# A change to a kernel

A Trainium2 kernel in raw Bass. Each change is traced through the code before it is run; then its result is given, and at the end why.

## The inputs

From the reference program:

~~~python
D_MODEL = 1024
BATCH = 1
SEQ = 1024
DEPTH = 1
DEC_BATCH = 8
DEC_SEQ = 8
PAST_LEN = 8192
PAGE_SIZE = 128
D_MIX = D_MODEL
D_S5 = D_MIX // 2
D_LRU = D_MIX - D_S5
S5_GROUP = 16
S5_GROUPS = D_S5 // S5_GROUP
S5_STATE = 64
LRU_HEADS = 8
LRU_HEAD_DIM = D_LRU // LRU_HEADS
CONV_W = 4
LRU_C = 8.0
N_MEM = 256
XA_HEADS = 4
XA_HEAD_DIM = D_MODEL // XA_HEADS
N_EXPERT_GROUPS = 4
EXPERTS_PER_GROUP = 8
N_EXPERTS = N_EXPERT_GROUPS * EXPERTS_PER_GROUP
TOP_K_IN_GROUP = 2
D_FF_EXPERT = D_MODEL // 4
EPS = 1e-6
kernel_name = "hymba_s5_rglru_hiermoe_step"
~~~

The reference program's inputs, by name, type and shape:

~~~text
x_prompt: float32 [1, 1024, 1024]
x_sample: float32 [8, 8, 1024]
mem_prompt: float32 [1, 256, 1024]
cache_mem_k: float32 [1, 8, 256, 4, 256]
cache_mem_v: float32 [1, 8, 256, 4, 256]
state_s5_re: float32 [1, 8, 32, 64]
state_s5_im: float32 [1, 8, 32, 64]
state_lru_h: float32 [1, 8, 512]
state_lru_conv: float32 [1, 8, 3, 512]
g_mix: float32 [1, 1024]
w_in: float32 [1, 1024, 1536]
s5_lam_re: float32 [1, 32, 64]
s5_lam_im: float32 [1, 32, 64]
s5_log_dt: float32 [1, 32]
s5_b_re: float32 [1, 32, 64, 16]
s5_b_im: float32 [1, 32, 64, 16]
s5_c_re: float32 [1, 32, 16, 64]
s5_c_im: float32 [1, 32, 16, 64]
s5_d: float32 [1, 32, 16]
s5_w_glu: float32 [1, 512, 512]
s5_b_glu: float32 [1, 512]
lru_conv_w: float32 [1, 4, 512]
lru_conv_b: float32 [1, 512]
lru_w_a: float32 [1, 8, 64, 64]
lru_b_a: float32 [1, 8, 64]
lru_w_x: float32 [1, 8, 64, 64]
lru_b_x: float32 [1, 8, 64]
lru_lam: float32 [1, 512]
w_out: float32 [1, 1024, 1024]
g_xa: float32 [1, 1024]
g_mem: float32 [1, 1024]
xa_w_q: float32 [1, 1024, 1024]
xa_w_k: float32 [1, 1024, 1024]
xa_w_v: float32 [1, 1024, 1024]
xa_w_o: float32 [1, 1024, 1024]
g_moe: float32 [1, 1024]
moe_w_group: float32 [1, 1024, 4]
moe_w_expert: float32 [1, 1024, 32]
moe_w_gate: float32 [1, 32, 1024, 256]
moe_w_up: float32 [1, 32, 1024, 256]
moe_w_down: float32 [1, 32, 256, 1024]
g_final: float32 [1024]
~~~

## The kernel

This version passes the check below. Parts that the changes do not touch are left out, as marked.

~~~python
import math
from contextlib import ExitStack
import concourse.bass as bass
from concourse import mybir
D = 1024
P = 128
KD = D // P
SEQ = 1024
NB, DS = 8, 8
TOK = SEQ + NB * DS
NT = (TOK + P - 1) // P
ROWS = [min(P, TOK - i * P) for i in range(NT)]
CHUNKS = [(0, 512), (512, 512), (1024, TOK - 1024)]
DH = 512
CT = DH // P
GRP, GC, GN = 32, 16, 64
GP = GRP // 2
L = 8
CK = SEQ // L
CS = CK + NB
NM = 256
MT = NM // P
# ... lines 23 to 32 left out
COL, _at = {}, 0
for _n, _k in VECS:
    COL[_n] = _at
    _at += _k
NVEC = _at
SEMS = """x_in0 x_in1 x_in2 par_in lam_in bnat_in state_in gate_w_in win_in0 win_in1
wkv_in0 wkv_in1 wkv_in2 glu_in u_out u_in y_out y_in klag_out t_in
tp_full tp_free ta_full ta_free ma_full ma_free md_full md_free
# ... lines 41 to 47 stand in the diff
x_go xw_in xg_in xt_full xt_free xgu_full xsilu_ok xprod_ok xht_full xhtm_ok xd_full xya_ok xyd_ok xy_st
f_in0 f_in1 f_in2 gf_in f_sum f_std f_out f_st0 f_st1 f_st2 fin_x"""
def hybrid_layer(nc, I, O, W):
    f32, i32, u32 = mybir.dt.float32, mybir.dt.int32, mybir.dt.uint32
    ALU, ACT, AX = mybir.AluOpType, mybir.ActivationFunctionType, mybir.AxisListType
    MUL, ADD, SUB = ALU.mult, ALU.add, ALU.subtract
    ctx = ExitStack()
    with ctx:
        def sb(name, shape, dt=f32):
            return ctx.enter_context(nc.sbuf_tensor(name, shape, dt))
        sem = {n: ctx.enter_context(nc.semaphore(n)) for n in SEMS.split()}
        bank = [ctx.enter_context(nc.psum_tensor(f"bank{b}", [P, 512], f32)) for b in range(8)]
        ident = sb("ident", [P, P])
        par = sb("par", [P, 232])
# ... lines 62 to 64 left out
        m4sp, m8sp, spt = sb("m4sp", [P, 4]), sb("m8sp", [P, 4]), sb("spt", [P, 24])
# ... lines 66 to 71 left out
        lh = sb("lh", [P, 1 + NB, CT])
        lc = sb("lc", [P, 1 + NB, 3, CT])
        rank_a = sb("arena", [P, 50960])
        def reg(at, *shape):
            n = 1
            for s in shape:
                n *= s
            ap = rank_a[:, at:at + n]
            if len(shape) == 1:
                return ap
            names = "abcdef"[:len(shape)]
            return ap.rearrange(f"p ({' '.join(names)}) -> p {' '.join(names)}", **dict(zip(names, shape)))
        R_KT, R_V, R_HT, R_UT, R_GL, R_XL = 0, 2048, 4096, 12800, 17152, 21504
        R_H, R_G, R_WR, R_TMP = 25964, 30572, 34668, 42860
        kt, vv = reg(R_KT, KD, NM), reg(R_V, MT, D)
        ht = reg(R_HT, KD, TOK)
        ut, gl = reg(R_UT, CT, TOK), reg(R_GL, CT, TOK)
        XLW = 3 + SEQ + NB * (3 + DS)
        xl = reg(R_XL, CT, XLW)
        hmat = reg(R_H, 2, GP, L + 1, GC)
        gmat = reg(R_G, GP, 2, P)
        tmat = reg(R_G, GRP, P)
# ... lines 94 to 104 left out
        GH = 8
        gnat = reg(R_GL, 2, GH, L, GC)
        gtmp = reg(R_GL + 2048, GH, L, GC)
        htmp = reg(R_GL + 2048, GH, L + 1, GC)
# ... lines 109 to 122 stand in the diff
            def __init__(self):
                self.n = -1
            def next(self):
                self.n += 1
                return self.n
        TP, TA, MA, MD = (0, 1), (6, 7), (2, 3), (4, 5)
        stin = [q16[:, 0, :], q16[:, 1, :]]
        xl_t = reg(R_HT + 8448, 2 * P)
        s5_t = reg(R_WR + 2048, 4, P)
# ... lines 132 to 138 stand in the diff
        HT_READY = [tile_fills(5), tile_fills(9), tile_fills(10)]
        G_TP0 = tile_fills(10) + 4
# ... lines 141 to 147 left out
        Y_TA0 = 8
# ... lines 149 to 198 left out
        def _(sp):
            for name, rows in VECS:
                sp.dma_start(parin[COL[name]:COL[name] + rows, :], I[name]).then_inc(sem["par_in"], 16)
            sp.dma_start(cstin[0:NB * 3 * CT, :], I["state_lru_conv"]).then_inc(sem["par_in"], 16)
            def load_x(n):
                if n >= 3:
                    sp.wait_ge(sem["tp_full"], tile_fills(n - 3))
# ... lines 206 to 209 left out
            for q, (w, half) in enumerate([("wk", 0), ("wk", 1), ("wv", 0)]):
                sp.dma_start(wkv[q][:, :, :], I[w][:, half * 512:half * 512 + 512].rearrange("(k p) n -> p k n", p=P)).then_inc(sem[f"wkv_in{q}"], 16)
# ... lines 212 to 215 left out
            for ri in range(2):
                sp.dma_start(bnat[:, ri, :, :], I["b"][ri]).then_inc(sem["bnat_in"], 16)
                for j in range(4):
                    for l in range(2):
                        sp.dma_start(craw[:, ri, j, 64 * l:64 * l + 64], I["c"][ri][j * P:j * P + P, :]).then_inc(sem["bnat_in"], 16)
            for s, c0 in ((0, DH), (1, 0)):
                sp.dma_start(win[s][:, :, :], I["w_in"][:, c0:c0 + 512].rearrange("(k p) n -> p k n", p=P)).then_inc(sem[f"win_in{s}"], 16)
            sp.wait_ge(sem["ma_full"], 2)
            sp.dma_start(wkv[0][:, :, :], I["wv"][:, 512:1024].rearrange("(k p) n -> p k n", p=P)).then_inc(sem["wkv_in0"], 16)
            for n in range(5, NT + MT):
                load_x(n)
# ... lines 227 to 250 stand in the diff
            sp.dma_start(O["lru_h_s"], ends[4:36, 0:P]).then_inc(sem["small_out"], 16)
            sp.dma_start(O["lru_c_p"], ends[0:12, P:2 * P]).then_inc(sem["small_out"], 16)
            sp.dma_start(O["lru_c_s"], ends[12:108, P:2 * P]).then_inc(sem["small_out"], 16)
            sp.wait_ge(sem["small_ok"], 3)
# ... lines 255 to 266 stand in the diff
            for g in range(2):
                sp.dma_start(xres[:, 4 * g:4 * g + 4, :], I["x"][512 * g:512 * g + 512, :].rearrange("(i p) d -> p i d", p=P)).then_inc(sem[f"x_res{g}"], 16)
            sp.dma_start(xres[0:ROWS[8], 8, :], I["x"][SEQ:TOK, :]).then_inc(sem["x_res2"], 16)
            sp.wait_ge(sem["small_out"], 128)
            sp.dma_start(wq[:, :, :], I["w_q"].rearrange("(k p) n -> p k n", p=P)).then_inc(sem["wq_in"], 16)
            sp.dma_start(wr[:, :, 0:NG], I["w_group"].rearrange("(k p) n -> p k n", p=P)).then_inc(sem["wr_in"], 16)
            sp.dma_start(wr[:, :, NG:], I["w_expert"].rearrange("(k p) n -> p k n", p=P)).then_inc(sem["wr_in"], 16)
            sp.wait_ge(sem["md_full"], 2 * NT)
            sp.dma_start(wo[:, :, :], I["w_o"].rearrange("(k p) n -> p k n", p=P)).then_inc(sem["wo_in"], 16)
            sp.wait_ge(sem["ma_full"], MA_Q)
            for b in range(NB):
                if b >= 2:
                    sp.wait_ge(sem["ma_full"], MA_PV + 16 + b - 1)
                for j, w in enumerate(("ck", "cv")):
                    sp.dma_start(cache[b % 2][:, j, :, :], I[w][b * NM:b * NM + NM, :].rearrange("(m p) d -> p m d", p=P)).then_inc(sem[f"cache_in{b % 2}"], 16)
# ... lines 282 to 290 left out
            sp.wait_ge(sem["ma_full"], MA_PV + 16 + NB)
            sp.wait_ge(sem["ma_free"], MA_PV + 16 + NB)
            for e in range(3):
                load_expert(e, ew[e], sem[f"ew_in{e}"])
            for i in range(NT):
                sp.wait_ge(sem["xn2_ok"], NT + i + 1)
                sp.dma_start(W["xn"][i * P:i * P + ROWS[i], :], xns[i % 2][0:ROWS[i], :]).then_inc(sem[f"xn2_st{i % 2}"], 16)
# ... lines 298 to 311 left out
            sp.dma_start(gfin[:, :], I["g_final"].to_broadcast([P, D])).then_inc(sem["gf_in"], 16)
            sp.wait_ge(sem["fin_x"], 1)
            for i in range(NT + 2):
                if i < NT:
# ... lines 316 to 318 left out
                    for c in range(2):
                        sp.dma_start(fy[i % 3][0:r, c, :], W["moe"][c * TOK + i * P:c * TOK + i * P + r, :]).then_inc(sem[f"f_in{i % 3}"], 16)
                if i >= 2:
                    o = i - 2
                    sp.wait_ge(sem["f_out"], o + 1)
                    dst = O["y_p"][o * P:o * P + P, :] if o < 8 else O["y_s"]
# ... lines 325 to 331 stand in the diff
            pool.wait_ge(sem["pool_own"], 1)
            nc.gpsimd.affine_select(out=ident[:, :], in_=ident[:, :], compare_op=ALU.not_equal, fill=1.0, base=0,
# ... lines 334 to 337 left out
            nc.gpsimd.memset(par[:, 104:136], 0.0).then_inc(sem["ident_ok"], 1)
            pool.wait_ge(sem["par_ok"], 1)
            for ri in range(2):
# ... lines 341 to 349 stand in the diff
            nc.gpsimd.memset(tri[:, :], 1.0).then_inc(sem["pool_own"], 1)
            nc.gpsimd.iota(iota[:, :], pattern=[[1, P]], base=0, channel_multiplier=0, allow_small_or_imprecise_dtypes=True).then_inc(sem["pool_own"], 1)
            nc.gpsimd.iota(val[:, :, :], pattern=[[P, NT], [TOK, 2]], base=1, channel_multiplier=1, allow_small_or_imprecise_dtypes=True).then_inc(sem["pool_own"], 1)
# ... lines 353 to 358 left out
            pool.wait_ge(sem["ma_full"], MA_PV + 16 + NB)
# ... lines 360 to 368 left out
            def fetch(slot, b, done):
                nc.gpsimd.indirect_dma_start(out=xg[b][:, :], out_offset=None, in_=W["xn"],
                                             in_offset=bass.IndirectOffsetOnAxis(ap=idxg[:, slot:slot + 1], axis=0),
                                             bounds_check=TOK - 1, oob_is_err=False).then_inc(sem[done], 16)
            def store(slot, b, done):
                nc.gpsimd.indirect_dma_start(out=W["moe"], out_offset=bass.IndirectOffsetOnAxis(ap=idxs[:, slot:slot + 1], axis=0),
                                             in_=yst[b % 2][:, :], in_offset=None,
                                             bounds_check=2 * TOK - 1, oob_is_err=False).then_inc(sem[done], 16)
# ... lines 377 to 402 left out
        def _(pe):
            tp, ta, ma, md = Count(), Count(), Count(), Count()
            def claim(ring, count, free):
                n = count.next()
                if n >= 2:
                    pe.wait_ge(sem[free], n - 1)
                return bank[ring[n % 2]]
# ... lines 410 to 423 left out
            def memory(q):
                pe.wait_ge(sem[f"wkv_in{q % 3}"], 16 * (q // 3 + 1))
                for m in range(MT):
# ... lines 427 to 429 left out
                    last.then_inc(sem["ma_full"], 1)
            for n in range(5):
                norm_t(n)
            pe.wait_ge(sem["tp_free"], 5)
            memory(0)
            memory(1)
            for m in range(MT):
                pe.wait_ge(sem["ma_free"], 4)
# ... lines 438 to 445 left out
            memory(2)
# ... lines 447 to 455 stand in the diff
                        b = claim(MA, ma, "ma_free")
                        for k in range(KD):
                            last = nc.tensor.matmul(b[:, 0:w], win[slot][:, k, m * P:m * P + P], ht[:, k, c0:c0 + w], start=k == 0, stop=k == KD - 1)
                        last.then_inc(sem["ma_full"], 1)
# ... lines 460 to 477 left out
            for h in range(GP // GH):
                pe.wait_ge(sem["gnat_ok"], h + 1)
                for q in range(GH * 2 // 4):
                    b = claim(TP, tp, "tp_free")
                    for j in range(4):
                        gp, ri = (q * 4 + j) // 2, (q * 4 + j) % 2
# ... lines 484 to 486 left out
            for q in range(4):
                for l in range(2):
                    b = claim(TA, ta, "ta_free")
                    for j in range(4):
                        gp = q * 4 + j
                        for ri in range(2):
# ... lines 493 to 506 stand in the diff
                for ri in range(2):
                    for l in range(2):
# ... lines 509 to 514 stand in the diff
            nc.tensor.transpose(b[0:108, P:2 * P], lc[:, :, :, :].rearrange("p s k c -> p (s k c)"), ident[:, :]).then_inc(sem["tp_full"], 1)
            pe.wait_ge(sem["end_ok"], 1)
            b = claim(TP, tp, "tp_free")
            for ri in range(2):
                nc.tensor.transpose(b[:, ri * P:ri * P + P], fin[:, ri, :, :].rearrange("p s g -> p (s g)"), ident[:, :])
# ... lines 520 to 536 stand in the diff
            for t0, t1 in TSPLIT:
                for m in range(CT):
                    b = claim(MA, ma, "ma_free")
                    for k in range(CT):
                        last = nc.tensor.matmul(b[:, 0:(t1 - t0) * CS], wglu[:, k, m * P:m * P + P], yd[:, k, t0 * CS:t1 * CS], start=k == 0, stop=k == CT - 1)
                    last.then_inc(sem["ma_full"], 1)
# ... lines 543 to 559 left out
            def query(ci):
                c0, w = CHUNKS[ci]
                for m in range(KD):
# ... lines 563 to 565 left out
                    last.then_inc(sem["ma_full"], 1)
            pe.wait_ge(sem["ys5_ok"], 3 * CT)
            pe.wait_ge(sem["ylru_ok"], CT)
# ... lines 569 to 573 left out
            pe.wait_ge(sem["tp_free"], TP_XA + 8)
            query(0)
            norm2_t(8, 0)
            pe.wait_ge(sem["tp_free"], TP_XA + 16)
            query(1)
            pe.wait_ge(sem["tp_free"], TP_XA + 18)
            query(2)
            def scores(s):
                c, h = s // XH, s % XH
                if s == 0:
                    pe.wait_ge(sem["ma_free"], MA_Q)
                for j in range(2):
                    b = claim(TA, ta, "ta_free")
                    for t in range(2):
                        c0 = c * 512 + (j * 2 + t) * P
# ... lines 589 to 594 stand in the diff
                    pe.wait_ge(sem["pn_ok"], 2 * s + j + 1)
                    b = claim(TP, tp, "tp_free")
# ... lines 597 to 602 left out
                pe.wait_ge(sem["tp_free"], tp.n + 1)
                h = s % XH
                for d in range(2):
# ... lines 606 to 608 left out
                    last.then_inc(sem["ma_full"], 1)
# ... lines 610 to 619 left out
            for s in range(NB):
                pe.wait_ge(sem["tp_free"], TP_S + 5 * s + 4)
# ... lines 622 to 626 left out
                last.then_inc(sem["ta_full"], 1)
# ... lines 628 to 634 left out
                pe.wait_ge(sem["tp_free"], TP_S + 5 * s + 5)
                b = claim(MA, ma, "ma_free")
                for k in range(KD):
                    c0 = 32 * (k // 2) + DS * (s % 4)
                    for m in range(MT):
                        last = nc.tensor.matmul(b[:, k * DS:k * DS + DS], cache[s % 2][:, 1, m, k * P:k * P + P], pts[:, m, c0:c0 + DS], start=m == 0, stop=m == MT - 1)
                last.then_inc(sem["ma_full"], 1)
# ... lines 642 to 644 left out
                pe.wait_ge(sem["tp_free"], TP_M + 2 * i + 2)
# ... lines 646 to 648 left out
                last.then_inc(sem["ma_full"], 1)
            pe.wait_ge(sem["ma_free"], MA_PV + 16 + NB)
# ... lines 651 to 738 left out
        def _(act):
            own = Count()
            ma, ta = Count(), Count()
            def link(ins):
                ins.then_inc(sem["act_own"], 1)
                act.wait_ge(sem["act_own"], own.next() + 1)
# ... lines 745 to 750 left out
            def drain(ring, count, full, out, w, func, free, **kw):
                n = count.next()
                act.wait_ge(sem[full], n + 1)
                nc.scalar.activation(out, bank[ring[n % 2]][0:out.shape[0], 0:w] if isinstance(w, int) else w(bank[ring[n % 2]]), func, **kw).then_inc(sem[free], 1)
# ... lines 755 to 761 left out
            for hf in range(2):
                for m in range(MT):
                    drain(MA, ma, "ma_full", vv[:, m, hf * 512:hf * 512 + 512], 512, ACT.Copy, "ma_free")
# ... lines 765 to 769 left out
            nc.scalar.activation(spt[:, 4:8], spt[:, 0:4], ACT.Exp, scale=-1.0).then_inc(sem["spx_ok"], 1)
# ... lines 771 to 774 left out
            act.wait_ge(sem["ma_full"], 8)
            for c0, w in CHUNKS:
                for m in range(CT):
                    if c0 < SEQ:
                        drain(MA, ma, "ma_full", xl[:, m, 3 + c0:3 + c0 + w], w, ACT.Copy, "ma_free")
                    else:
                        drain(MA, ma, "ma_full", xl[:, m, 3 + SEQ:].rearrange("p (s t) -> p s t", s=NB)[:, :, 3:],
                              lambda bk: bk[:, 0:NB * DS].rearrange("p (s t) -> p s t", s=NB), ACT.Copy, "ma_free")
            for c0, w in CHUNKS:
                for m in range(CT):
                    drain(MA, ma, "ma_full", ut[:, m, :].rearrange("p (t k) -> p t k", t=L)[:, :, c0 // L:(c0 + w) // L],
# ... lines 786 to 788 left out
            for q in range(4):
                for l in range(2):
                    n = ta.next()
                    act.wait_ge(sem["ta_full"], n + 1)
                    nc.scalar.activation(klag[0:GC, q * 4:q * 4 + 4, l, :], bank[TA[n % 2]][0:GC, :].rearrange("p (j n) -> p j n", j=4), ACT.Copy).then_inc(sem["ta_free"], 1)
# ... lines 794 to 806 stand in the diff
                        drain(MA, ma, "ma_full", dst[:, c0:c0 + w], w, ACT.Sigmoid, "ma_free", bias=bias)
# ... lines 808 to 822 stand in the diff
            for j, (t0, t1) in enumerate(TSPLIT):
                for m in range(CT):
                    i = j * CT + m
                    if i >= 2:
                        act.wait_ge(sem["ys5_ok"], i - 1)
                    drain(MA, ma, "ma_full", sig[i % 2][:, 0:(t1 - t0) * CS], (t1 - t0) * CS, ACT.Sigmoid, "ma_free",
                          bias=par[:, COL["s5_b_glu"] + m:COL["s5_b_glu"] + m + 1])
            def square2(i, done, junk_):
# ... lines 831 to 833 left out
                nc.scalar.activation(rstd[0:r, i:i + 1], ssq[0:r, i:i + 1], ACT.Sqrt, scale=1.0 / D, bias=zero1[0:r, 1:2]).then_inc(sem["sq2_ok"], 1)
            for i in range(NT):
                square2(i, 0, junk2)
            for c0, w in CHUNKS:
                for m in range(KD):
                    drain(MA, ma, "ma_full", qq[:, m, c0:c0 + w], w, ACT.Copy, "ma_free")
# ... lines 840 to 851 left out
                    ins.then_inc(sem["ta_free"], 1)
# ... lines 853 to 863 left out
                                     bias=smx[:, q_:q_ + 1], accum_out=srs[:, q_:q_ + 1]).then_inc(sem["ta_free"], 1)
# ... lines 865 to 921 left out
        def _(dve):
# ... lines 923 to 925 left out
            def link(*ins):
                for i in ins:
                    i.then_inc(sem["dve_own"], 1)
                    own.next()
                dve.wait_ge(sem["dve_own"], own.n + 1)
# ... lines 931 to 941 left out
            V.tensor_copy(par[:, 136:232], b[:, 136:232]).then_inc(sem["tp_free"], 1)
            dve.wait_ge(sem["dve_own"], own.n + 1)
            dve.wait_ge(sem["tp_free"], 1)
# ... lines 945 to 947 left out
            def xn(n):
# ... lines 949 to 956 left out
                                    par[:, col + 4 * hf:col + 4 * hf + 4].unsqueeze(2).to_broadcast([P, 4, r]), MUL).then_inc(sem["tp_free"], 1)
# ... lines 958 to 972 left out
                            V.tensor_copy(kt[:, 4 * hf:4 * hf + 4, m * P:m * P + P], b[:, :].rearrange("p (k t) -> p k t", k=4)).then_inc(sem["tp_free"], 1)
            dve.wait_ge(sem["spx_ok"], 1)
# ... lines 975 to 986 left out
            V.tensor_scalar(m8sp[:, :], acc, -8.0, None, MUL).then_inc(sem["spx_ok"], 1)
# ... lines 988 to 1023 left out
            V.tensor_copy(sp7[:, :, :], b[:, 0:7 * GP].rearrange("p (j g) -> p j g", j=7)).then_inc(sem["tp_free"], 1)
            dve.wait_ge(sem["tp_free"], tp.n + 1)
            dve.wait_ge(sem["ma_full"], 8)
            for ri in range(2):
# ... lines 1028 to 1030 left out
                V.tensor_copy(cnat[64:128, ri, :, :], bv[64:128, :, 1, :]).then_inc(sem["tp_free"], 1)
            b = full()
            V.tensor_copy(h0t[:, :, :, :], b[:, 0:256].rearrange("p (r s g) -> p r s g", r=2, s=NB)).then_inc(sem["tp_free"], 1)
            dve.wait_ge(sem["tp_free"], tp.n + 1)
# ... lines 1035 to 1038 left out
                     [ptmp[:, 64 * r:64 * r + 16 * m].rearrange("p (m g) -> p m g", m=m) for r in range(2)])
            dve.wait_ge(sem["bnat_in"], 16 * 18)
            cmul([bbar[:, r, :, :] for r in range(2)], [bnat[:, r, :, :] for r in range(2)],
                 [sp7[:, 2 + r, :].unsqueeze(2).to_broadcast([P, GP, GC]) for r in range(2)],
                 [hmat[:, r, :, 0, :] for r in range(2)])
            dve.wait_ge(sem["kv_out"], 32)
            for h in range(GP // GH):
                gs = slice(h * GH, h * GH + GH)
                sh = [P, GH, L + 1, GC]
                cv = [cnat[:, r, gs, :].unsqueeze(2).to_broadcast(sh) for r in range(2)]
                pv = [pw[:, r, :, gs].rearrange("p t g -> p g t").unsqueeze(3).to_broadcast(sh) for r in range(2)]
                hr, hi = hmat[:, 0, gs, :, :], hmat[:, 1, gs, :, :]
# ... lines 1051 to 1055 left out
            V.tensor_copy(spt[:, 0:1], spt[:, 0:1]).then_inc(sem["h_ok"], 1)
            for h in range(GP // GH):
# ... lines 1058 to 1069 left out
                for f in range(4):
                    b = full()
                    gp = h * GH + 2 * f
                    V.tensor_copy(gmat[:, gp:gp + 2, :, :].rearrange("p g r n -> p (g r n)"), b[:, :]).then_inc(sem["tp_free"], 1)
            dve.wait_ge(sem["ma_free"], 20)
            xs = [xl[:, c, 3 + SEQ:].rearrange("p (s t) -> p s t", s=NB) for c in range(CT)]
            for c in range(CT):
# ... lines 1077 to 1081 left out
                link(V.tensor_scalar(xc[:, c, 0:SEQ], xl[:, c, 0:SEQ], cw[0], cb, MUL, ADD),
                     V.tensor_scalar(xcs, xs[c][:, :, 0:DS], cw[0], cb, MUL, ADD))
                for k in range(1, 4):
                    a_ = V.scalar_tensor_tensor(xc[:, c, 0:SEQ], xl[:, c, k:k + SEQ], cw[k], xc[:, c, 0:SEQ], MUL, ADD)
                    b_ = V.scalar_tensor_tensor(xcs, xs[c][:, :, k:k + DS], cw[k], xcs, MUL, ADD)
# ... lines 1087 to 1093 stand in the diff
            p2 = [ptmp2[:, 64 + 16 * r:80 + 16 * r] for r in range(2)]
            link(V.memset(cost[:, :, 0:1], 1.0), V.memset(sint[:, :, 0:1], 0.0), V.tensor_copy(ph[0], sp7[:, 4, :]), V.tensor_copy(ph[1], sp7[:, 5, :]))
            k = 1
            while k < CK:
                w = [st_flat[:, r * 1024:r * 1024 + GP * k].rearrange("p (g k) -> p g k", g=GP) for r in range(2)]
                cmul([t[:, :, k:2 * k] for t in tab], [t[:, :, 0:k] for t in tab], [a.unsqueeze(2).to_broadcast([P, GP, k]) for a in ph], w)
                cmul(p2, ph, ph, pt)
# ... lines 1101 to 1128 stand in the diff
            cmul([fin[:, r, :, :] for r in range(2)], [h0t[:, r, :, :] for r in range(2)], a8, w8)
            link(V.tensor_tensor(fin[:, 0, :, :], fin[:, 0, :, :], sv[0], ADD), V.tensor_tensor(fin[:, 1, :, :], fin[:, 1, :, :], sv[1], ADD))
            for h in range(GP // GH):
                gs = slice(h * GH, h * GH + GH)
                s0, s1 = st[:, 0, gs, 0:CK], st[:, 1, gs, 0:CK]
                co, si = cost[:, gs, :], sint[:, gs, :]
                for sgn in (0, 1):
# ... lines 1136 to 1138 left out
                    if sgn == 0:
                        link(*[V.tensor_tensor_scan(st[:, r, g, 0:CK], sp7[:, 6, g:g + 1].to_broadcast([P, CK]), st[:, r, g, 0:CK], 0.0, MUL, ADD)
                               for g in range(h * GH, h * GH + GH) for r in range(2)])
            V.tensor_copy(finp[:, :, :], st[:, :, :, CK - 1]).then_inc(sem["end_ok"], 1)
            dve.wait_ge(sem["end_ok"], 1)
# ... lines 1144 to 1149 stand in the diff
            dve.wait_ge(sem["tp_free"], tp.n + 1)
            V.tensor_copy(spt[:, 0:1], spt[:, 0:1]).then_inc(sem["small_ok"], 1)
            b = full()
            link(V.tensor_copy(s5_t[:, 0:2, :], b[:, 0:2 * P].rearrange("p (j n) -> p j n", j=2)))
            V.tensor_copy(s5_t[0:GP, 2:4, :], b[0:GP, 2 * P:].rearrange("p (j n) -> p j n", j=2)).then_inc(sem["tp_free"], 1)
# ... lines 1155 to 1160 stand in the diff
            for j, (t0, t1) in enumerate(TSPLIT):
                for m in range(CT):
                    i = j * CT + m
                    dve.wait_ge(sem["ma_free"], 84 + i + 1)
                    w = (t1 - t0) * CS
                    V.tensor_tensor(ut[:, m, :].rearrange("p (k t) -> p t k", t=L)[:, t0:t1, :],
                                    yd[:, m, t0 * CS:t1 * CS].rearrange("p (t k) -> p t k", k=CS),
                                    sig[i % 2][:, 0:w].rearrange("p (t k) -> p t k", k=CS), MUL).then_inc(sem["ys5_ok"], 1)
            def resid(i, done):
# ... lines 1170 to 1172 left out
                for nh in range(2):
# ... lines 1174 to 1176 left out
                    V.tensor_tensor(xs_, xs_, bank[MD[n % 2]][0:r, :], ADD).then_inc(sem["md_free"], 1)
# ... lines 1178 to 1196 left out
                    dve.wait_ge(sem["ta_full"], n + 1)
# ... lines 1198 to 1203 left out
                    dve.wait_ge(sem["ta_free"], Y_TA0 + GRP + 2 * s + j + 1)
# ... lines 1205 to 1213 left out
                                  b[:, :].rearrange("p (t m c) -> p t m c", t=2, m=2)).then_inc(sem["tp_free"], 1)
# ... lines 1215 to 1221 left out
                        V.tensor_copy(ktb[:, 4 * hf:4 * hf + 4, m * P:m * P + P], b[:, :].rearrange("p (k t) -> p k t", k=4)).then_inc(sem["tp_free"], 1)
# ... lines 1223 to 1226 left out
                dve.wait_ge(sem["ta_full"], n + 1)
                link(V.tensor_reduce(smx[:, q_:q_ + 1], bank[TA[n % 2]][:, 0:NM], AX.X, ALU.max))
                V.tensor_scalar(smx[:, q_:q_ + 1], smx[:, q_:q_ + 1], -(XD ** -0.5), None, MUL).then_inc(sem["mx_ok"], 1)
                dve.wait_ge(sem["ta_free"], Y_TA0 + GRP + 16 + s + 1)
# ... lines 1231 to 1233 left out
                V.tensor_copy(pts[:, :, :], b[:, 0:2 * P].rearrange("p (m c) -> p m c", m=2)).then_inc(sem["tp_free"], 1)
# ... lines 1235 to 1241 left out
            dve.wait_ge(sem["ma_free"], MA_R)
            dve.wait_ge(sem["ma_full"], MA_R)
# ... lines 1244 to 1387 left out
def kernel(**inputs):
# ... lines 1389 to 1400 left out
    I = {"x": dram_in("x", _np.concatenate([a["x_prompt"].reshape(SEQ, D), a["x_sample"].reshape(NB * DS, D)])),
# ... lines 1402 to 1416 left out
        I[name] = dram_in(name, a[name].reshape(rows, P))
    for key, name in (("w_a", "lru_w_a"), ("w_x", "lru_w_x")):
        v = dram_in(name, a[name].reshape(CT, 2, 64, 64))
        I[key] = [v[:, h, :, :].rearrange("c i j -> i c j") for h in range(2)]
    shapes = [("y_p", (1, SEQ, D)), ("y_s", (NB, DS, D)), ("mem_k", (1, 1, NM, XH, XD)), ("mem_v", (1, 1, NM, XH, XD)),
              ("s5_re_p", (1, 1, GRP, GN)), ("s5_im_p", (1, 1, GRP, GN)), ("lru_h_p", (1, 1, DH)), ("lru_c_p", (1, 1, 3, DH)),
              ("s5_re_s", (1, NB, GRP, GN)), ("s5_im_s", (1, NB, GRP, GN)), ("lru_h_s", (1, NB, DH)), ("lru_c_s", (1, NB, 3, DH))]
    flat = {"y_p": (SEQ, D), "y_s": (NB * DS, D), "mem_k": (NM, D), "mem_v": (NM, D), "s5_re_p": (GP, P), "s5_im_p": (GP, P),
            "lru_h_p": (CT, P), "lru_c_p": (3 * CT, P), "s5_re_s": (NB * GP, P), "s5_im_s": (NB * GP, P),
            "lru_h_s": (NB * CT, P), "lru_c_s": (NB * 3 * CT, P)}
# ... lines 1427 to 1433 stand in the diff
~~~

## The check

Each version is built for the chip and then run in the instruction-level simulator with its race detector on. The run must end, and the outputs must be finite and agree with the reference within bounds. A version can fail by a data race, a semaphore race, a deadlock, NaN or inf, wrong values, a read of memory that it has not written, or a refusal by the build. The simulator fills memory that was never written with NaN and refuses most reads of bytes that still belong to an earlier tile.

## Change 1, to the kernel above

~~~diff
--- before.py
+++ after.py
@@ -41,7 +41,7 @@
 act_own dve_own pool_own ident_ok std_ok xn_ok
 dt_ok ang_ok trig_ok scal_ok bbar_ok gnat_ok g_read h_ok klag_ok wab_zero t_zero small_ok
 par_ok spx_ok xc_ok gates_ok te_ok sqrt_arg sq_ok ylru_ok xc_read s_ok end_ok hs_ok ydc_ok yg_ok
-kv_grp in_grp t_read gates_mm s_mm lru_ends kv_out small_out chunk_out ys5_ok
+kv_grp in_grp t_read gates_mm s_mm lru_ends kv_out small_out chunk_out ut_in kv_in ys5_ok
 wout_in wq_in wo_in x_res0 x_res1 x_res2 sq2_ok xn2_ok xn2_st0 xn2_st1 mx_ok exp_ok pn_ok cache_in0 cache_in1
 q_st wr_in consts_ok lg_ok gexp_ok edif_ok eexp_ok a_ok r48_ok ro_ok ctl_ok idx_ok
 ew_in0 ew_in1 ew_in2 ew_in3 xg_clear xg_in0 xg_in1 xg_in2 xg_in3 t_full t_free gu_full silu_ok prod_ok ht_full htm_ok d_full ya_ok yd_done y_st0 y_st1
@@ -109,14 +109,14 @@
         klag = reg(R_GL, GP, 2, P)
         uch = reg(R_WR + 4096, GRP, CS)
         xc = reg(R_TMP + 300, CT, TOK)
-        tr, ti, ts_ = (reg(R_TMP + 300 + 4352 + 1088 * s, TOK) for s in range(3))
-        cost, sint = reg(R_HT, GP, CK), reg(R_HT + 2048, GP, CK)
-        st = reg(R_HT + 4096, 2, GP, CS)
+        lru_w = [[reg(a + 1088 * s, TOK) for s in range(3)] for a in (R_TMP + 300 + 4352, R_KT)]
+        cost, sint = reg(R_KT, GP, CK), reg(R_V, GP, CK)
+        st = reg(R_XL, 2, GP, CS)
         wglu = reg(R_WR, CT, DH)
-        rot1, rot2 = reg(R_WR + 2048, GH, CK), reg(R_WR + 3072, GH, CK)
+        rot1, rot2 = reg(R_UT + 1024, GH, CK), reg(R_UT + 2048, GH, CK)
         yd = reg(R_XL, CT, TOK)
         sig = [reg(R_WR + 2560 + 408 * s, 408) for s in range(2)]
-        wab = reg(R_WR + 2048, 2, CT, P)
+        wab = reg(R_UT, 2, CT, P)
         parin = q16[:, 0, :]
         cstin = q16[:, 1, :]
         class Count:
@@ -132,7 +132,7 @@
         TSPLIT = [(0, 3), (3, 6), (6, 8)]
         junk = reg(R_UT, D)
         ptmp2 = sb('ptmp2', [P, 96])
-        st_flat = reg(R_HT + 4096, 2 * GP * CS)
+        st_flat = reg(R_XL, 2 * GP * CS)
         rot = [rot1, rot2]
         def tile_fills(n):
             return 1 + 2 * (n + 1) + (4 if n >= 5 else 0)
@@ -227,24 +227,35 @@
             sp.wait_ge(sem["ma_free"], 8)
             sp.dma_start(O["mem_k"].rearrange("(m p) d -> p m d", p=P), kst[:, :, :]).then_inc(sem["kv_out"], 16)
             sp.dma_start(O["mem_v"].rearrange("(m p) d -> p m d", p=P), vv[:, :, :]).then_inc(sem["kv_out"], 16)
+            sp.wait_ge(sem["tp_free"], tile_fills(4) + 4)
+            sp.dma_start(W["kt"], kt[:, :, :].rearrange("p k m -> p (k m)")).then_inc(sem["kv_out"], 16)
             sp.wait_ge(sem["ma_full"], 20)
             sp.dma_start(win[0][:, :, :], I["w_in"][:, 1024:1536].rearrange("(k p) n -> p k n", p=P)).then_inc(sem["win_in0"], 16)
             sp.wait_ge(sem["ma_free"], 8 + 24)
             sp.dma_start(W["u"].rearrange("(k p) t -> p k t", p=P), ut[:, :, :]).then_inc(sem["u_out"], 16)
             sp.wait_ge(sem["u_out"], 16)
-            sp.wait_ge(sem["ma_full"], 44)
+            sp.wait_ge(sem["ma_full"], 32)
             for t in range(L):
                 sp.dma_start(uch[16 * (L - 1 - t):16 * (L - t), :, :], W["u"].rearrange("(g c) (t k) -> t c g k", c=GC, t=L)[t]).then_inc(sem["u_in"], 16)
             sp.wait_ge(sem["wab_zero"], 1)
             for a, w in enumerate(("w_a", "w_x")):
                 for h in range(2):
                     sp.dma_start(wab[64 * h:64 * h + 64, a, :, 64 * h:64 * h + 64], I[w][h]).then_inc(sem["gate_w_in"], 16)
-            sp.dma_start(wglu[:, :, :], I["w_glu"].rearrange("(k p) n -> p k n", p=P)).then_inc(sem["glu_in"], 16)
             sp.wait_ge(sem["t_zero"], 1)
             sp.wait_ge(sem["klag_out"], 16)
             for s in range(L):
                 sp.dma_start(tmat[16 * (L - 1 - s):16 * (L - s), :, 16 * s:P],
                              W["klag"].rearrange("c (g n) -> c g n", g=GRP)[:, :, 0:P - 16 * s]).then_inc(sem["t_in"], 16)
+            sp.wait_ge(sem["ma_full"], 60)
+            sp.dma_start(wglu[:, :, :], I["w_glu"].rearrange("(k p) n -> p k n", p=P)).then_inc(sem["glu_in"], 16)
+            sp.wait_ge(sem["ta_free"], Y_TA0 + GRP)
+            for t in range(L):
+                sp.dma_start(W["y"].rearrange("(g c) (t k) -> t c g k", c=GC, t=L)[t], uch[16 * t:16 * t + 16, :, :]).then_inc(sem["y_out"], 16)
+            sp.wait_ge(sem["y_out"], 16 * L)
+            sp.dma_start(yd[:, :, :], W["y"].rearrange("(k p) t -> p k t", p=P)).then_inc(sem["y_in"], 16)
+            sp.wait_ge(sem["ma_full"], 84)
+            sp.wait_ge(sem["end_ok"], 1)
+            sp.dma_start(ut[:, :, :], W["u"].rearrange("(k p) t -> p k t", p=P)).then_inc(sem["ut_in"], 16)
             sp.wait_ge(sem["small_ok"], 2)
             ends = xl_t
             sp.dma_start(O["lru_h_p"], ends[0:4, 0:P]).then_inc(sem["small_out"], 16)
@@ -255,12 +266,9 @@
             for ri in range(2):
                 sp.dma_start(O["s5_s"][ri], s5_t[:, ri, :]).then_inc(sem["small_out"], 16)
                 sp.dma_start(O["s5_p"][ri], s5_t[0:GP, 2 + ri, :]).then_inc(sem["small_out"], 16)
-            sp.wait_ge(sem["ta_free"], Y_TA0 + GRP)
-            for t in range(L):
-                sp.dma_start(W["y"].rearrange("(g c) (t k) -> t c g k", c=GC, t=L)[t], uch[16 * t:16 * t + 16, :, :]).then_inc(sem["y_out"], 16)
-            sp.wait_ge(sem["y_out"], 16 * L)
             sp.wait_ge(sem["ylru_ok"], CT)
-            sp.dma_start(yd[:, :, :], W["y"].rearrange("(k p) t -> p k t", p=P)).then_inc(sem["y_in"], 16)
+            sp.dma_start(kt[:, :, :].rearrange("p k m -> p (k m)"), W["kt"]).then_inc(sem["kv_in"], 16)
+            sp.dma_start(vv[:, :, :], O["mem_v"].rearrange("(m p) d -> p m d", p=P)).then_inc(sem["kv_in"], 16)
             sp.wait_ge(sem["ta_full"], Y_TA0 + GRP)
             sp.dma_start(wout[:, :, :], I["w_out"].rearrange("(k p) n -> p k n", p=P)).then_inc(sem["wout_in"], 16)
             sp.wait_ge(sem["ys5_ok"], 3 * CT)
@@ -325,7 +333,7 @@
                     sp.dma_start(dst, fo[o % 3][0:ROWS[o], :]).then_inc(sem[f"f_st{o % 3}"], 16)
             for o in range(3):
                 sp.wait_ge(sem[f"f_st{o}"], 48)
-            sp.wait_ge(sem["kv_out"], 32)
+            sp.wait_ge(sem["kv_out"], 48)
         @block.gpsimd
         def _(pool):
             nc.gpsimd.memset(ident[:, :], 0.0).then_inc(sem["pool_own"], 1)
@@ -341,9 +349,9 @@
                 pool.dma_start(stin[ri], I["state_s5"][ri]).then_inc(sem["state_in"], 16)
             pool.wait_ge(sem["klag_ok"], 8)
             pool.dma_start(W["klag"].rearrange("c (g n) -> c g n", g=GRP), klag[0:16, :, :, :].rearrange("c a b n -> c (a b) n")).then_inc(sem["klag_out"], 16)
-            pool.wait_ge(sem["ma_full"], 44)
+            pool.wait_ge(sem["u_out"], 16)
             nc.gpsimd.memset(wab[:, :, :, :], 0.0).then_inc(sem["wab_zero"], 1)
-            pool.wait_ge(sem["ma_full"], 84)
+            pool.wait_ge(sem["ma_full"], 52)
             nc.gpsimd.memset(tmat[:, :, :], 0.0).then_inc(sem["t_zero"], 1)
             pool.wait_ge(sem["md_full"], 2 * NT)
             nc.gpsimd.memset(ones[:, :], 1.0).then_inc(sem["pool_own"], 1)
@@ -447,9 +455,10 @@
             memory(3)
             for n in range(8, NT + MT):
                 norm_t(n)
-            def project(g, slot, fills):
+            def project(g, slot, fills, chunks=range(3)):
                 pe.wait_ge(sem[f"win_in{slot}"], fills * 16)
-                for ci, (c0, w) in enumerate(CHUNKS):
+                for ci in chunks:
+                    c0, w = CHUNKS[ci]
                     if g == 0:
                         pe.wait_ge(sem["tp_free"], HT_READY[ci])
                     for m in range(CT):
@@ -493,14 +502,7 @@
                             last = nc.tensor.matmul(b[0:GC, j * P:j * P + P], bbar[64 * l:64 * l + 64, ri, gp, :],
                                                     hmat[64 * l:64 * l + 64, ri, gp, 0:L, :].rearrange("p t c -> p (t c)"), start=ri == 0, stop=ri == 1)
                     last.then_inc(sem["ta_full"], 1)
-            project(2, 0, 2)
-            pe.wait_ge(sem["gate_w_in"], 64)
-            for c in range(CT):
-                pe.wait_ge(sem["xc_ok"], c + 1)
-                for a in range(2):
-                    for c0, w in CHUNKS:
-                        b = claim(MA, ma, "ma_free")
-                        nc.tensor.matmul(b[:, 0:w], wab[:, a, c, :], xc[:, c, c0:c0 + w], start=True, stop=True).then_inc(sem["ma_full"], 1)
+            project(2, 0, 2, [0])
             pe.wait_ge(sem["u_in"], 16 * L)
             for gp in range(GP):
                 b = claim(MA, ma, "ma_free")
@@ -509,6 +511,31 @@
                         last = nc.tensor.matmul(b[64 * l:64 * l + 64, ri * CS:ri * CS + CS], gmat[:, gp, ri, 64 * l:64 * l + 64],
                                                 uch[:, 2 * gp + l, :], start=True, stop=True)
                 last.then_inc(sem["ma_full"], 1)
+            project(2, 0, 2, [1, 2])
+            def gates(c):
+                if c == 0:
+                    pe.wait_ge(sem["gate_w_in"], 64)
+                    pe.wait_ge(sem["xc_ok"], CT)
+                for a in range(2):
+                    for c0, w in CHUNKS:
+                        b = claim(MA, ma, "ma_free")
+                        nc.tensor.matmul(b[:, 0:w], wab[:, a, c, :], xc[:, c, c0:c0 + w], start=True, stop=True).then_inc(sem["ma_full"], 1)
+            gates(0)
+            pe.wait_ge(sem["hs_ok"], 1)
+            pe.wait_ge(sem["t_in"], 16 * L)
+            for gp in range(GP):
+                if gp == GP // 2:
+                    gates(1)
+                for l in range(2):
+                    b = claim(TA, ta, "ta_free")
+                    g, o = 2 * gp + l, 0
+                    nc.tensor.matmul(b[:, o:o + CS], tmat[:, g, :], uch[:, g, :], start=True, stop=False)
+                    for ri in range(2):
+                        last = nc.tensor.matmul(b[:, o + 1:o + CS], hmat[64 * l:64 * l + 64, ri, gp, 1:L + 1, :].rearrange("p t c -> p (t c)"),
+                                                st[64 * l:64 * l + 64, ri, gp, 0:CS - 1], start=False, stop=ri == 1)
+                    last.then_inc(sem["ta_full"], 1)
+            gates(2)
+            gates(3)
             pe.wait_ge(sem["lru_ends"], 1)
             b = claim(TP, tp, "tp_free")
             nc.tensor.transpose(b[0:36, 0:P], lh[:, :, :].rearrange("p s c -> p (s c)"), ident[:, :])
@@ -520,17 +547,6 @@
             for ri in range(2):
                 last = nc.tensor.transpose(b[0:GP, (2 + ri) * P:(3 + ri) * P], finp[:, ri, :], ident[:, :])
             last.then_inc(sem["tp_full"], 1)
-            pe.wait_ge(sem["hs_ok"], 1)
-            pe.wait_ge(sem["t_in"], 16 * L)
-            for gp in range(GP):
-                for l in range(2):
-                    b = claim(TA, ta, "ta_free")
-                    g, o = 2 * gp + l, 0
-                    nc.tensor.matmul(b[:, o:o + CS], tmat[:, g, :], uch[:, g, :], start=True, stop=False)
-                    for ri in range(2):
-                        last = nc.tensor.matmul(b[:, o + 1:o + CS], hmat[64 * l:64 * l + 64, ri, gp, 1:L + 1, :].rearrange("p t c -> p (t c)"),
-                                                st[64 * l:64 * l + 64, ri, gp, 0:CS - 1], start=False, stop=ri == 1)
-                    last.then_inc(sem["ta_full"], 1)
             pe.wait_ge(sem["glu_in"], 16)
             for c in range(CT):
                 pe.wait_ge(sem["yg_ok"], c + 1)
@@ -589,6 +605,7 @@
                         for d in range(2):
                             last = nc.tensor.matmul(b[:, t * NM:t * NM + NM], qq[:, 2 * h + d, c0:c0 + P], kt[:, 2 * h + d, :], start=d == 0, stop=d == 1)
                     last.then_inc(sem["ta_full"], 1)
+            pe.wait_ge(sem["kv_in"], 32)
             scores(0)
             for s in range(8):
                 for j in range(2):
@@ -794,13 +811,21 @@
                     act.wait_ge(sem["ta_free"], n + 1)
                     nc.scalar.nop().then_inc(sem["klag_ok"], 1)
             act.wait_ge(sem["klag_out"], 16)
-            for c0, w in CHUNKS:
-                for m in range(CT):
-                    drain(MA, ma, "ma_full", gl[:, m, c0:c0 + w], w, ACT.Gelu_apprx_tanh, "ma_free")
-            act.wait_ge(sem["spx_ok"], 2)
-            for c in range(CT):
-                if c >= 1:
-                    act.wait_ge(sem["ylru_ok"], c)
+            def glu_gate(chunks):
+                for c0, w in chunks:
+                    for m in range(CT):
+                        drain(MA, ma, "ma_full", gl[:, m, c0:c0 + w], w, ACT.Gelu_apprx_tanh, "ma_free")
+            glu_gate(CHUNKS[0:1])
+            act.wait_ge(sem["small_ok"], 1)
+            for gp in range(GP):
+                drain(MA, ma, "ma_full", st[:, :, gp, :], lambda bk: bk[:, 0:2 * CS].rearrange("p (r k) -> p r k", r=2), ACT.Copy, "ma_free")
+            glu_gate(CHUNKS[1:])
+            def lru_gates(c):
+                tr, ti, ts_ = lru_w[c % 2]
+                if c == 1:
+                    act.wait_ge(sem["end_ok"], 1)
+                if c >= 2:
+                    act.wait_ge(sem["ylru_ok"], c - 1)
                 for a, dst in enumerate((tr, ti)):
                     for c0, w in CHUNKS:
                         bias = par[:, COL[("lru_b_a", "lru_b_x")[a]] + c:][:, 0:1]
@@ -808,15 +833,27 @@
                 act.wait_ge(sem["ma_free"], ma.n + 1)
                 link(nc.scalar.activation(ts_[:, :], tr[:, :], ACT.Tanh, scale=m4sp[:, c:c + 1]))
                 nc.scalar.activation(tr[:, :], tr[:, :], ACT.Exp, scale=m8sp[:, c:c + 1]).then_inc(sem["te_ok"], 1)
+            def lru_root(c):
+                ts_ = lru_w[c % 2][2]
                 act.wait_ge(sem["sqrt_arg"], c + 1)
                 nc.scalar.activation(ts_[:, :], ts_[:, :], ACT.Sqrt, scale=-1.0).then_inc(sem["sq_ok"], 1)
-            act.wait_ge(sem["small_ok"], 1)
-            for gp in range(GP):
-                drain(MA, ma, "ma_full", st[:, :, gp, :], lambda bk: bk[:, 0:2 * CS].rearrange("p (r k) -> p r k", r=2), ACT.Copy, "ma_free")
-            for g in range(GRP):
-                n = ta.next()
-                act.wait_ge(sem["ta_full"], n + 1)
-                nc.scalar.activation(uch[:, g, :], bank[TA[n % 2]][:, 0:CS], ACT.Copy).then_inc(sem["ta_free"], 1)
+            def s5_out(g0, g1):
+                for g in range(g0, g1):
+                    n = ta.next()
+                    act.wait_ge(sem["ta_full"], n + 1)
+                    nc.scalar.activation(uch[:, g, :], bank[TA[n % 2]][:, 0:CS], ACT.Copy).then_inc(sem["ta_free"], 1)
+            act.wait_ge(sem["spx_ok"], 2)
+            lru_gates(0)
+            s5_out(0, 4)
+            lru_root(0)
+            s5_out(4, GRP // 2)
+            lru_gates(1)
+            s5_out(GRP // 2, GRP // 2 + 4)
+            lru_root(1)
+            s5_out(GRP // 2 + 4, GRP)
+            for c in (2, 3):
+                lru_gates(c)
+                lru_root(c)
             for c in range(CT):
                 act.wait_ge(sem["ydc_ok"], c + 1)
                 nc.scalar.activation(yd[:, c, :], yd[:, c, :], ACT.Gelu_apprx_tanh).then_inc(sem["yg_ok"], 1)
@@ -1087,7 +1124,7 @@
                     link(a_, b_)
                 V.tensor_copy(spt[:, 0:1], spt[:, 0:1]).then_inc(sem["xc_ok"], 1)
                 dve.wait_ge(sem["xc_ok"], c + 1)
-            dve.wait_ge(sem["ma_full"], 44)
+            dve.wait_ge(sem["kv_out"], 48)
             tab = [cost, sint]
             ph = [ptmp2[:, 16 * r:16 * r + 16] for r in range(2)]
             pt = [ptmp2[:, 32 + 16 * r:48 + 16 * r] for r in range(2)]
@@ -1101,28 +1138,8 @@
                 link(V.tensor_copy(ph[0], p2[0]), V.tensor_copy(ph[1], p2[1]))
                 k *= 2
             V.tensor_copy(spt[:, 0:1], spt[:, 0:1]).then_inc(sem["small_ok"], 1)
-            for c in range(CT):
-                xcc = xc[:, c, :]
-                dve.wait_ge(sem["te_ok"], c + 1)
-                link(V.tensor_tensor(xcc, xcc, ti[:, :], MUL), V.tensor_scalar(tr[:, :], tr[:, :], 0.5, 0.5, MUL, ADD))
-                link(V.scalar_tensor_tensor(ti[:, :], ts_[:, :], -1.0, tr[:, :], ADD, MUL))
-                link(V.scalar_tensor_tensor(tr[:, :], ti[:, :], 2.0, tr[:, :], ADD, MUL))
-                V.scalar_tensor_tensor(ti[:, :], ts_[:, :], 1.0, tr[:, :], ADD, MUL).then_inc(sem["sqrt_arg"], 1)
-                dve.wait_ge(sem["sq_ok"], c + 1)
-                link(V.scalar_tensor_tensor(ts_[:, :], ts_[:, :], 2.0, tr[:, :], MUL, MUL))
-                link(V.tensor_tensor(ts_[:, :], ts_[:, :], xcc, MUL))
-                a0 = ti[:, SEQ:].rearrange("p (s t) -> p s t", s=NB)[:, :, 0]
-                b0 = ts_[:, SEQ:].rearrange("p (s t) -> p s t", s=NB)[:, :, 0]
-                hl = par[:, COL["state_lru_h"]:COL["state_lru_h"] + NB * CT].rearrange("p (s c) -> p s c", s=NB)[:, :, c]
-                link(V.tensor_tensor(spt[:, 8:16], a0, hl, MUL))
-                link(V.tensor_tensor(b0, b0, spt[:, 8:16], ADD), V.memset(a0, 0.0))
-                link(V.tensor_tensor_scan(xcc, ti[:, :], ts_[:, :], 0.0, MUL, ADD))
-                link(V.tensor_copy(lh[:, 0:1, c], xcc[:, SEQ - 1:SEQ]), V.tensor_copy(lh[:, 1:, c], xcc[:, SEQ:].rearrange("p (s t) -> p s t", s=NB)[:, :, DS - 1]))
-                if c == 0:
-                    dve.wait_ge(sem["ma_free"], 44)
-                V.tensor_tensor(gl[:, c, :], gl[:, c, :], xcc, MUL).then_inc(sem["ylru_ok"], 1)
-            V.tensor_copy(spt[:, 0:1], spt[:, 0:1]).then_inc(sem["lru_ends"], 1)
-            dve.wait_ge(sem["ma_free"], 84)
+            dve.wait_ge(sem["u_out"], 16)
+            dve.wait_ge(sem["ma_free"], 52)
             a8 = [pw[:, r, L, :].unsqueeze(1).to_broadcast([P, NB, GP]) for r in range(2)]
             sv = [st[:, r, :, CK:].rearrange("p g s -> p s g") for r in range(2)]
             w8 = [rot[r][:, 0, :].rearrange("p (s g) -> p s g", s=NB) for r in range(2)]
@@ -1144,6 +1161,28 @@
             link(V.tensor_copy(st[:, 0, :, CK - 1:CS - 1], h0t[:, 0, :, :].rearrange("p s g -> p g s")),
                  V.tensor_copy(st[:, 1, :, CK - 1:CS - 1], h0t[:, 1, :, :].rearrange("p s g -> p g s")))
             V.tensor_copy(spt[:, 0:1], spt[:, 0:1]).then_inc(sem["hs_ok"], 1)
+            for c in range(CT):
+                xcc = xc[:, c, :]
+                tr, ti, ts_ = lru_w[c % 2]
+                dve.wait_ge(sem["te_ok"], c + 1)
+                link(V.tensor_tensor(xcc, xcc, ti[:, :], MUL), V.tensor_scalar(tr[:, :], tr[:, :], 0.5, 0.5, MUL, ADD))
+                link(V.scalar_tensor_tensor(ti[:, :], ts_[:, :], -1.0, tr[:, :], ADD, MUL))
+                link(V.scalar_tensor_tensor(tr[:, :], ti[:, :], 2.0, tr[:, :], ADD, MUL))
+                V.scalar_tensor_tensor(ti[:, :], ts_[:, :], 1.0, tr[:, :], ADD, MUL).then_inc(sem["sqrt_arg"], 1)
+                dve.wait_ge(sem["sq_ok"], c + 1)
+                link(V.scalar_tensor_tensor(ts_[:, :], ts_[:, :], 2.0, tr[:, :], MUL, MUL))
+                link(V.tensor_tensor(ts_[:, :], ts_[:, :], xcc, MUL))
+                a0 = ti[:, SEQ:].rearrange("p (s t) -> p s t", s=NB)[:, :, 0]
+                b0 = ts_[:, SEQ:].rearrange("p (s t) -> p s t", s=NB)[:, :, 0]
+                hl = par[:, COL["state_lru_h"]:COL["state_lru_h"] + NB * CT].rearrange("p (s c) -> p s c", s=NB)[:, :, c]
+                link(V.tensor_tensor(spt[:, 8:16], a0, hl, MUL))
+                link(V.tensor_tensor(b0, b0, spt[:, 8:16], ADD), V.memset(a0, 0.0))
+                link(V.tensor_tensor_scan(xcc, ti[:, :], ts_[:, :], 0.0, MUL, ADD))
+                link(V.tensor_copy(lh[:, 0:1, c], xcc[:, SEQ - 1:SEQ]), V.tensor_copy(lh[:, 1:, c], xcc[:, SEQ:].rearrange("p (s t) -> p s t", s=NB)[:, :, DS - 1]))
+                if c == 0:
+                    dve.wait_ge(sem["ma_free"], 60)
+                V.tensor_tensor(gl[:, c, :], gl[:, c, :], xcc, MUL).then_inc(sem["ylru_ok"], 1)
+            V.tensor_copy(spt[:, 0:1], spt[:, 0:1]).then_inc(sem["lru_ends"], 1)
             b = full()
             link(V.tensor_copy(xl_t[0:36, 0:P], b[0:36, 0:P]))
             V.tensor_copy(xl_t[0:108, P:2 * P], b[0:108, P:2 * P]).then_inc(sem["tp_free"], 1)
@@ -1155,6 +1194,7 @@
             dve.wait_ge(sem["tp_free"], tp.n + 1)
             V.tensor_copy(spt[:, 0:1], spt[:, 0:1]).then_inc(sem["small_ok"], 1)
             dve.wait_ge(sem["y_in"], 16)
+            dve.wait_ge(sem["ut_in"], 16)
             for c in range(CT):
                 V.scalar_tensor_tensor(yd[:, c, :], ut[:, c, :], par[:, COL["s5_d"] + c:COL["s5_d"] + c + 1], yd[:, c, :], MUL, ADD).then_inc(sem["ydc_ok"], 1)
             dve.wait_ge(sem["yg_ok"], CT)
@@ -1427,7 +1467,7 @@
     O = {n: nc.dram_tensor("out_" + n, flat[n], f32, kind="ExternalOutput").ap() for n, _ in shapes}
     O["s5_p"], O["s5_s"] = [O["s5_re_p"], O["s5_im_p"]], [O["s5_re_s"], O["s5_im_s"]]
     W = {n: nc.dram_tensor("work_" + n, s, f32, kind="Internal").ap()
-         for n, s in (("u", (DH, TOK)), ("y", (DH, TOK)), ("klag", (GC, GRP * P)), ("xn", (TOK, D)), ("moe", (2 * TOK, D)))}
+         for n, s in (("u", (DH, TOK)), ("y", (DH, TOK)), ("klag", (GC, GRP * P)), ("kt", (P, KD * NM)), ("xn", (TOK, D)), ("moe", (2 * TOK, D)))}
     hybrid_layer(nc, I, O, W)
     r = _run(nc, [arrays], core_ids=[0])
     return tuple(r.results[0]["out_" + n].reshape(s) for n, s in shapes)
~~~

### Trace

1. Hunks in order.
 - SEMS gains `ut_in` and `kv_in`.
 - Regions: a second `lru_w` set at R_KT; `cost`/`sint` move to R_KT/R_V; `st`/`st_flat` to R_XL; `rot1`/`rot2` to R_UT+1024 and +2048; `wab` to R_UT.
 - SP: a third store on `kv_out` (`W["kt"]`); `uch` load gated on ma_full 32 instead of 44; `wglu`, y store and `yd` load reordered; `ut` reload; `kt`/`vv` reload; final wait `kv_out` 48.
 - Pool: `wab` memset after u_out 16; `tmat` memset after ma_full 52.
 - PE: `project` takes chunks; gates split around the S5 output loop; `kv_in` wait before scores.
 - ACT: drains reordered to match, with `s5_out` interleaved.
 - DVE: tables wait `kv_out` 48; state scan moves before the LRU loop; `ut_in` wait.
 - Host: DRAM tensor `kt` (P, 2048).

2. MA counts. Memory gives 8, two projections give 32, `project(2, 0, 2, [0])` gives 36, the 16 state fills give 52, the remaining chunks 60, and gates 66, 72, 78, 84. ACT drains 4 Gelu, 16 state, 8 Gelu, then 6 per gate. Orders agree. Waits on 52 (state drained, gmat read), 60 (projections) and 84 (all gates) name the right points.

3. Can PE, ACT and DVE block each other? PE does gates(0), then needs hs_ok. DVE reaches hs_ok from ma_free 52, which precedes gates. ACT does `lru_gates(0)`, `s5_out(0, 4)`, then needs sqrt_arg 1, which DVE gives after hs_ok and te_ok 1, without PE. PE then fills TA groups 0..15 as ACT drains 4..15, and does gates(1) at gp 8. ACT follows the same order. gates(2) and (3) come after group 31 on both sides; c=2 needs ylru_ok 1, c=3 needs 2. The SP chain (t_zero from 52, wglu from 60, ta_free 40, ma_full 84, end_ok 1, small_ok 2) waits on nothing behind itself. No cycle appears.

4. R_XL. `st` is 2·16·136 = 4352 words at 21504..25856, over `xl` and under `yd`. Conv reads of `xl` precede the tables on DVE; ACT writes `st` after small_ok 1, which follows the tables. `yd` is loaded after `sp.wait_ge(sem["ta_free"], Y_TA0 + GRP)` and y_out; by ta_free 40 every matmul reading `st` is finished, and DVE's `st` writes preceded hs_ok. Closed.

5. R_UT. `wab` is 12800..13824, `rot1` 13824..14848, `rot2` 14848..15872: disjoint. Old `ut` is stored before u_out 16, which Pool and DVE both await. The reload waits ma_full 84 (`wab` reads over) and end_ok 1 (rotation over). DVE reads it after `dve.wait_ge(sem["ut_in"], 16)`.

6. R_WR and R_HT. Does `uch` at ma_full 32 hit weights still in use? It begins at R_WR+4096 = 38764 and ends at 43116, below `xc` at 43160. The definition of `win` is left out; if slot 1 is the upper half, its only projection is over by 32. `ht` is read until 60, and tables and state no longer overlay it, so the late chunks are intact.

7. R_KT and R_V. `cost` is 0..2048, `sint` 2048..4096, and `lru_w[1]` 0..3264 overlays both. ACT's c=1 waits end_ok 1, after the second rotation. The reload waits `ylru_ok` CT, past c=3, and PE waits kv_in 32, the whole total. The `kt` store waits tp_free 1+10+4 = 15, the four memory transposes after five tiles. `cost` waits for 48, all three stores, so that wait has only one meaning.

8. The semaphore `kv_out` has another waiter. SP now issues:
 `sp.dma_start(O["mem_k"]...kst...).then_inc(sem["kv_out"], 16)`
 `sp.dma_start(O["mem_v"]...vv...).then_inc(sem["kv_out"], 16)`
 `sp.wait_ge(sem["tp_free"], tile_fills(4) + 4)`
 `sp.dma_start(W["kt"], ...).then_inc(sem["kv_out"], 16)`.
 On DVE the unchanged line `dve.wait_ge(sem["kv_out"], 32)` still stands before the hmat/G build. Before the change 32 was the total, so it meant both stores had landed. Now 48 can arrive.

9. Is the third store ordered behind that wait? Its only new gate is tp_free 15, given by DVE's early memory copies; DVE passes 15 long before the kv_out wait, since tiles 5 and later and the state transposes come between. SP does not wait on kv_out between the stores, so all three can be in flight at once.

10. Does one SP queue keep them in order? The Trainium skill's DMA page says completion is not FIFO per issuing engine, that engines finish independently, and that two DMAs in flight sharing a semaphore let a wait pass on the later one's increments. So 32 can be met by mem_v plus kt with mem_k unfinished, or by mixed partial counts. Nothing before the wait (bnat_in 288, tp_free, ma_full 8) tells DVE that the mem_k store finished.

11. Consequence. The wait presumably protects `kst` from DVE's next writes; where `kst` lies is left out, so an overwrite of live bytes is not shown. The ambiguous wait itself is shown, whatever the layout. Of the other shared semaphores seen, `small_out` 128, `y_out` 128, `kv_in` 32 and `gate_w_in` 64 are awaited at their full totals.

12. DRAM. Reading `O["mem_v"]` and `W["kt"]` back follows ylru_ok 4, which follows DVE's wait on 48, so both stores have landed. `W["u"]` is reread after u_out.

13. Weighing. Regions, counts and engine order hold on the printed lines. The one fault is the DVE wait on `kv_out` at 32, now met by different subsets of three unordered stores. It lies ahead of every relocated buffer's use by the tables. The forecast is a semaphore race at that wait; any data race on `kst` would be its consequence.

Verdict before the run: it fails with a semaphore race (chance of passing: 17 in 100).

### Result

The version failed with a semaphore race.

~~~text
SemaphoreRace: DVE (I-5169) waits for semaphore $166 kv_out >= 32, which can be met by SP (I-113) (incremented it to 16), SP (I-114) (incremented it to 32) and also by SP (I-114) (incremented it to 32), SP (I-116) (incremented it to 48): on hardware the wait may pass after either.
~~~

## Trying a fix

Step 8 found it: the wait is DVE's `kv_out` at 32; SP I-113, I-114 and I-116 are the `mem_k`, `mem_v` and `W["kt"]` stores. The third needs its own count, which also keeps any left-out wait at 32 sound.

~~~diff
--- before.py
+++ after.py
@@ -42,5 +42,5 @@
 dt_ok ang_ok trig_ok scal_ok bbar_ok gnat_ok g_read h_ok klag_ok wab_zero t_zero small_ok
 par_ok spx_ok xc_ok gates_ok te_ok sqrt_arg sq_ok ylru_ok xc_read s_ok end_ok hs_ok ydc_ok yg_ok
-kv_grp in_grp t_read gates_mm s_mm lru_ends kv_out small_out chunk_out ut_in kv_in ys5_ok
+kv_grp in_grp t_read gates_mm s_mm lru_ends kv_out kt_out small_out chunk_out ut_in kv_in ys5_ok
 wout_in wq_in wo_in x_res0 x_res1 x_res2 sq2_ok xn2_ok xn2_st0 xn2_st1 mx_ok exp_ok pn_ok cache_in0 cache_in1
 q_st wr_in consts_ok lg_ok gexp_ok edif_ok eexp_ok a_ok r48_ok ro_ok ctl_ok idx_ok
@@ -229,5 +229,5 @@
             sp.dma_start(O["mem_v"].rearrange("(m p) d -> p m d", p=P), vv[:, :, :]).then_inc(sem["kv_out"], 16)
             sp.wait_ge(sem["tp_free"], tile_fills(4) + 4)
-            sp.dma_start(W["kt"], kt[:, :, :].rearrange("p k m -> p (k m)")).then_inc(sem["kv_out"], 16)
+            sp.dma_start(W["kt"], kt[:, :, :].rearrange("p k m -> p (k m)")).then_inc(sem["kt_out"], 16)
             sp.wait_ge(sem["ma_full"], 20)
             sp.dma_start(win[0][:, :, :], I["w_in"][:, 1024:1536].rearrange("(k p) n -> p k n", p=P)).then_inc(sem["win_in0"], 16)
@@ -334,5 +334,6 @@
             for o in range(3):
                 sp.wait_ge(sem[f"f_st{o}"], 48)
-            sp.wait_ge(sem["kv_out"], 48)
+            sp.wait_ge(sem["kv_out"], 32)
+            sp.wait_ge(sem["kt_out"], 16)
         @block.gpsimd
         def _(pool):
@@ -1125,5 +1126,5 @@
                 V.tensor_copy(spt[:, 0:1], spt[:, 0:1]).then_inc(sem["xc_ok"], 1)
                 dve.wait_ge(sem["xc_ok"], c + 1)
-            dve.wait_ge(sem["kv_out"], 48)
+            dve.wait_ge(sem["kt_out"], 16)
             tab = [cost, sint]
             ph = [ptmp2[:, 16 * r:16 * r + 16] for r in range(2)]
~~~

Now `kv_out` totals 32, so DVE's earlier wait again needs both output stores. The tables then need `kt_out` 16, so `cost` and `sint` cannot overwrite `kt` or `vv` early. SP's end waits for both totals. The costs are one more semaphore and no new cycle, since the `kt` store depends only on `tp_free` 15. The main risk is an overlap in the left-out lines, around the earlier `uch` load or the moved regions, hidden by this first fault. Chance of passing: 77 in 100.

The patched version passed the check.

The pass confirms that `kv_out` at 32 is sound once the `kt` store counts on `kt_out`, and that no second fault trips the check; the patched version was not run on a chip. The `kt` store does not depend on `tp_free` 15 alone: it also stands behind SP's earlier waits, such as `ma_free` 8. The patch adds none of them, so it still makes no new cycle. The patch cures the fault. It gives up no overlap and no part of the change, and costs one semaphore. The left-out waits at 32 that the cause allows for are a possibility, not shown. No printed place needs the same mending.

## Why change 1 failed

The rule is the Trainium skill's (DMA page): DMAs in flight on one semaphore can fill each other's counts, and one queue does not complete in order. Before the change 32 was the whole total, so the same line meant that both stores had landed.

On a chip the wait could pass with the `mem_k` store unfinished. Whether DVE then overwrites bytes still being stored depends on where `kst` lies, which is left out. That harm is not run.

The trace in hindsight. The forecast before the run was right. Step 8 decided it by finding the old wait at 32 after the total rose to 48; steps 9 and 10 showed that nothing orders the third store behind it. Recounted and holding: 1+10+4 = 15 for `tp_free`, the MA counts 36, 52, 60 and 84, and the region bounds 25856, 43116 and 15872. Step 6 rested on the left-out definition of `win`, and step 11 on the left-out place of `kst`. The patched version alters only the semaphore of the `kt` store and the waits on it, so the doubts over regions and engine order in steps 2 to 7 are settled as far as the check goes. Whether live `kst` bytes were at risk stays open.

To carry over. When a change adds a DMA to a semaphore that already has waiters, find each wait on it and check that its value is still the total that can have arrived by then, unless the new DMA is ordered behind that wait or behind the completion of the DMAs whose increments the wait counts.
